# A change to a kernel

A Trainium2 kernel in raw Bass. Each change is traced through the code before it is run; then its result is given, and at the end why.

## The inputs

From the reference program:

~~~python
D_MODEL = 1024
BATCH = 1
SEQ = 256
DEPTH = 2
D_FF = 2816
CHUNK = 128
A_GROUPS = 8
A_GROUP_DIM = 128
A_WIDTH = A_GROUPS * A_GROUP_DIM
B_HEAD_DIM = 64
B_WIDTH = D_MODEL
B_HEADS = B_WIDTH // B_HEAD_DIM
DECAY_LORA = 64
AAA_LORA = 64
MV_LORA = 32
GATE_WIDTH = 2 * D_MODEL
SHIFT_WIDTH_FIRST = 3 * B_WIDTH + DECAY_LORA + AAA_LORA
SHIFT_WIDTH_REST = SHIFT_WIDTH_FIRST + MV_LORA
IN_WIDTH_FIRST = GATE_WIDTH + 2 * A_WIDTH + SHIFT_WIDTH_FIRST
IN_WIDTH_REST = GATE_WIDTH + 2 * A_WIDTH + SHIFT_WIDTH_REST
NORM_EPS = 1e-6
LN_EPS = 1e-5
GN_EPS = 64e-5
_first_inputs = first_inputs
_narrow_inputs = first_inputs
N_MIXERS = 2
HEAD_DIM = 64
FOX_HEADS = D_MODEL // HEAD_DIM
DIL_HEADS = D_MODEL // HEAD_DIM
DIL_CONFIGS = ((128, 1), (512, 4), (2048, 16))
N_DIL_GROUPS = len(DIL_CONFIGS)
ROPE_THETA = 500000.0
ROPE_DIM = HEAD_DIM // 4
Q_BLOCK = 128
EPS = 1e-6
MACARON_WEIGHT = 0.5
N_SUBLAYERS = 3
N_FOX_LAYERS = (DEPTH + 1) // 2
N_DIL_LAYERS = DEPTH // 2
def setup_inputs(seed=0):
    out = dict(first_inputs(seed))
    for name, value in second_inputs(seed + 1).items():
        if name != "x":
            out[name + "_2"] = value
    return out
def setup_inputs(seed=0):
    import zlib
    import numpy as np
    out = dict(_drawn_inputs(seed))
    spreads = {}
    factors = {'mod_b_2': 8.0,
     'norm_g_2': 8.0,
     'fox_b_f_2': 2.909,
     'fox_q_g_2': 8.0,
     'fox_k_g_2': 8.0,
     'dil_q_g_2': 8.0,
     'dil_k_g_2': 8.0}
    for name, (base, spread) in spreads.items():
        noise = np.random.default_rng([zlib.crc32(name.encode()), seed]).standard_normal(out[name].shape)
        drawn = base * np.exp(spread * noise) if base else spread * noise
        out[name] = __import__('jax').numpy.asarray(drawn.astype(out[name].dtype))
    for name, factor in factors.items():
        out[name] = (out[name] * factor).astype(out[name].dtype)
    return out
~~~

## The kernel

This version passes the check below. Parts that the changes do not touch are left out, as marked.

~~~python
import numpy as np
import concourse.bass as bass
from concourse import mybir
F32 = mybir.dt.float32
F32R = mybir.dt.float32r
I32 = mybir.dt.int32
I8 = mybir.dt.int8
ALU = mybir.AluOpType
ACT = mybir.ActivationFunctionType
AX = mybir.AxisListType
P = 128
T = 256
D = 1024
DT = D // P
# ... lines 15 to 20 left out
TPU = 16
# ... lines 22 to 77 left out
TOKENS = np.arange(T).reshape(T // 4, 4).T.reshape(T)
TILES = ([("f", 0, 0)] + [(kind, s, 0) for s in range(4) for kind in "qkv"],
# ... lines 80 to 84 left out
WIDTH = ((P, 2 * P), (4 * P, 4 * P))
MASK_AT = ((0, P), (0, 4 * P))
FILL_K = (4, 6)
def attention_steps(l):
# ... lines 89 to 130 left out
    order = ("values", "o", "turn", "probs", "logits", "copy", "gate", "gate_log", "gate_sum", "decay", "reduce", "exp",
             "scale", "root", "norm")
    halves = 2 * len(TILES[l])
# ... lines 134 to 154 left out
class Plan:
# ... lines 156 to 158 left out
        self.emptied = {"act": 0, "dve": 0}
        self.order = []
# ... lines 161 to 165 left out
    def use(self, key, engine, at_once=True):
        self.uses[key] = (len(self.order), engine)
        self.order.append(key)
        if at_once:
            self.fill(key)
            self.empty(key)
# ... lines 172 to 177 left out
    def stream(self, key, count=1):
# ... lines 179 to 189 left out
def make_plan():
    p = Plan()
    def ffn(i):
# ... lines 193 to 197 left out
        for d in range(DT // 2):
            p.use(("down", i, d), "dve")
            if i < MOD_NETWORKS:
                MOD_AT["ffn", i, MOD_FFN + d] = len(MOD_AT)
    for l in range(2):
# ... lines 203 to 209 stand in the diff
            p.use(("a", l, s), "act")
        if l:
            for s in range(4):
                p.use(("vr", l, s), "act")
        p.use(("kksum", l), "dve", at_once=False)
        for s in range(4):
            p.use(("va", l, s), "act")
# ... lines 217 to 315 left out
        elif i in (4, 6):
            p.load_units((13, 36)[(i - 4) // 2] + 4)
# ... lines 318 to 323 stand in the diff
def build_program(nc, src, out):
    sem = {}
    def signal(name):
        sem[name] = nc.alloc_semaphore(name)
        return sem[name]
    at = [nc.sbuf_base + (-nc.sbuf_base) % 64]
    def place(name, shape, dt=F32, where=None):
# ... lines 331 to 335 left out
        return nc.alloc_sbuf_tensor_at(name, list(shape), dt, offset=where)
# ... lines 337 to 346 left out
    mod = place("modulation", [P, 144])
    c_rows = place("condition_rows", [P, D])
    gain2 = place("modulated_gain", [P, 6, DT])
    gate2 = place("residual_gate", [P, 6, DT])
    one_less_ka = place("one_less_ka", [P, 2, DT])
    rstd = place("rstd", [P, T])
# ... lines 353 to 356 left out
    def over(name, shape, kb, dt=F32):
        return place(name, shape, dt, where=arena + int(kb * KB))
# ... lines 359 to 364 stand in the diff
    decay = over("decay", [P, NCH, D], 24)
    a_ = over("a", [P, DT, T], 32)
# ... lines 367 to 377 left out
    B = 78
    raw_shift = over("raw_shift", [P, 2, 2, T + 1], B)
# ... lines 380 to 436 left out
    sv = nc.alloc_psum_tensor("solve_banks", [P, 5, 512], F32)
# ... lines 438 to 442 left out
    def col(name, i=0, l=None):
        a = COL[name if l is None else (name, l)] + i
        return cols[:, a:a + 1]
    def wide(ap, n, dim=1):
        shape = list(ap.shape)
        return ap.unsqueeze(dim).to_broadcast(shape[:dim] + [n] + shape[dim:])
# ... lines 449 to 455 left out
    halves_used = signal("halves_used")
    lin_filled = signal("lin_filled")
    emptied = {"act": signal("emptied_by_act"), "dve": signal("emptied_by_dve")}
# ... lines 459 to 465 left out
    root_ready = signal("root_ready")
    h_temp_ready = signal("h_temp_ready")
# ... lines 468 to 473 stand in the diff
    c_ready = signal("c_ready")
    mixed = signal("mixed")
# ... lines 476 to 549 left out
        for key in keys:
# ... lines 551 to 589 left out
    def gu_key(n):
        return "gu", n // FT, n % FT
    def wait_filled(eng, key):
        eng.wait_ge(lin_filled, PLAN.filled[key])
        return lin[:, PLAN.uses[key][0] % 3, :]
    def wait_emptied(eng, key):
        _, engine, count = PLAN.uses[key]
        eng.wait_ge(emptied[engine], count)
    def pairs(bank):
        return bank.rearrange("p (a t) -> p a t", a=2)
    FFN_AT = {}
    for i in range(8):
        FFN_AT[i] = 2 * PLAN.unit["ffn", i]
    MIX_AT = {m: 2 * PLAN.unit["mix", m] for m in range(4)}
    OUT_AT = {m: 2 * PLAN.unit["out", m] for m in range(4)}
    HALVES = 2 * PLAN.units
    X_FROM = {1: ("down", 0), 2: ("out", 0), 3: ("down", 1), 4: ("down", 2), 5: ("out", 1), 6: ("down", 3),
              8: ("down", 4), 9: ("out", 2), 10: ("down", 5), 11: ("down", 6), 12: ("out", 3), 13: ("down", 7)}
    NORM_OF = {key: n for n, key in X_FROM.items() if n < 13}
    norm_bank = sv[:, 4, 0:T]
    def shift_of(n, c):
        l, sub = divmod(n - 7, 3)
        at_ = 72 * l + 24 * sub + c
        return mod[:, at_:at_ + 1]
    NORM_STEPS = ((0,), (1,), (2, 3), (4, 5), (6, 7))
    def pairs_left(n):
        return range({0: 4, 7: 0}.get(n, 3), 4)
    def h_out(n, part, c):
        o = h[:, part, c, :]
# ... lines 619 to 624 stand in the diff
        elif n == 7:
            eng.wait_ge(x_normed, i + 1)
        else:
            wait_emptied(eng, (*X_FROM[n], i))
    with nc.Block() as block:
        @block.sync
        def _(sp):
# ... lines 632 to 636 left out
            sp.dma_start(mod[:], src["mod_b"]).then_inc(consts_loaded, 16)
# ... lines 638 to 702 left out
        def _(act):
            steps = [0]
            next_half = [0]
            def link(ins):
                steps[0] += 1
                ins.then_inc(act_step, 1)
                act.wait_ge(act_step, steps[0])
            def keep_ahead(w, ahead=AHEAD):
                while next_half[0] <= min(w + ahead, HALVES - 1):
                    n = next_half[0]
                    item = PLAN.item_of["unit", n // 2]
                    act.wait_ge(raw_loaded[item % RAW_SLOTS], 16 * (item // RAW_SLOTS + 1))
                    if n >= SPLIT_SLOTS:
                        act.wait_ge(*half_free[n - SPLIT_SLOTS])
                    nc.scalar.activation(split[:, n % SPLIT_SLOTS, 0, :],
                                         raw[:, item % RAW_SLOTS, (n % 2) * HALF * P:(n % 2 + 1) * HALF * P],
                                         ACT.Copy).then_inc(hi_ready, 1)
                    next_half[0] += 1
# ... lines 721 to 730 left out
            def norm(n):
                if n:
# ... lines 733 to 738 stand in the diff
                    split_h(n)
            def norm_square(n, i):
                x_wait(act, n, i)
                square(("norm", n, i), x[:, 2 * i:2 * i + 2, :])
# ... lines 743 to 751 stand in the diff
                        nc.scalar.activation(h[:, 0, c:c + len(tiles), :],
                                             pieces[:, c // 2 % 2, c % 2:c % 2 + len(tiles), :], ACT.Copy)\
                            .then_inc(h_hi_ready, 1)
                    else:
                        for c in tiles:
                            ins = nc.scalar.activation(h_out(n, 0, c), h_in(n, pieces[:, c // 2 % 2, c % 2, :]),
                                                       ACT.Identity, bias=shift_of(n, c))
                        ins.then_inc(h_hi_ready, 1)
            def ffn(i):
                base = FFN_AT[i]
# ... lines 762 to 772 stand in the diff
                for d in range(4):
                    halves = down_halves(d)
                    keep_ahead(base + 2 * FT + halves[1])
                    early_square(("down", i), d)
# ... lines 777 to 795 stand in the diff
                    if s in (10, 11):
                        key_square(l, s - 10)
                keep_ahead(base + 2 * 13 - 1)
# ... lines 799 to 802 left out
                for s in range(4):
                    bank = wait_filled(act, ("a", l, s))
                    for i in range(2):
                        ins = nc.scalar.activation(a_[:, 2 * s + i, :], bank[:, i * T:(i + 1) * T], ACT.Sigmoid,
                                                   bias=col("a0", 2 * s + i, l))
                    ins.then_inc(emptied["act"], 1)
                if l:
                    for s in range(4):
# ... lines 811 to 816 left out
                        ins.then_inc(emptied["act"], 1)
# ... lines 818 to 829 left out
                for s in range(4):
                    keep_ahead(base + 2 * (17 + s) + 1, 2 if s == 3 else AHEAD)
                    if s == 1:
                        act.wait_ge(va_mean, l + 1)
                        for j in range(NCH):
                            ins = nc.scalar.activation(va_scratch[:, j, :], va[:, j, :], ACT.Square,
                                                       bias=va_stat[:, 0, j:j + 1], accum_out=va_stat[:, 1, j:j + 1])
                        link(ins)
                        nc.scalar.activation(va_stat[:, 2, :], va_stat[:, 1, :], ACT.Sqrt, scale=1.0 / D,
                                             bias=c_("ln_eps")).then_inc(va_rooted, 1)
                    if s == 3:
                        act.wait_ge(va_scaled, l + 1)
                        for j in range(NCH):
                            ins = nc.scalar.activation(va[:, j, :], va[:, j, :], ACT.Identity,
                                                       scale=va_stat[:, 2, j:j + 1], bias=va_stat[:, 3, j:j + 1])
# ... lines 845 to 944 left out
            def attention(l):
                base, out = MIX_AT[2 + l], OUT_AT[2 + l]
# ... lines 947 to 952 left out
                for step, n in ATTENTION[l]:
# ... lines 954 to 963 left out
                    elif step == "root":
# ... lines 965 to 968 left out
                        nc.scalar.activation(qk_rs[:, m % 2, :], qk_ms[:, m % 2, :], ACT.Sqrt, scale=1.0 / HD,
                                             bias=c_("norm_eps")).then_inc(qk_rooted, 1)
# ... lines 971 to 989 left out
                    elif step == "probs":
# ... lines 991 to 995 left out
                        nc.scalar.activation(pt[:, n % 2, :, 0:w], sv[:, 2:4, 0:w], ACT.Copy).then_inc(turn_read, 1)
                    elif step == "o":
                        act.wait_ge(values_done, TASKS * l + 2 * n + 2)
                        nc.scalar.activation(o_hi[:, n, :], o_bank, ACT.Copy).then_inc(o_hi_ready, 1)
# ... lines 1000 to 1002 left out
            def copy_tile(l, n):
# ... lines 1004 to 1007 left out
                if kind == "v":
                    if s >= 2:
                        act.wait_ge(values_done, TASKS * l + 4 * (s - 1))
                    nc.scalar.activation(vtok[:, s % 2, g, :, :], bank, ACT.Copy).then_inc(emptied["act"], 1)
# ... lines 1012 to 1018 left out
                nc.scalar.activation(qk_tok[:, m % 2, i, :], bank, ACT.Copy).then_inc(emptied["act"], 1)
            for i in range(4):
# ... lines 1021 to 1026 stand in the diff
                rwkv(l)
                ffn(2 * l + 1)
            norm(6)
# ... lines 1030 to 1034 left out
        def _(dve):
# ... lines 1036 to 1038 left out
            def link(ins):
                steps[0] += 1
                ins.then_inc(dve_step, 1)
                dve.wait_ge(dve_step, steps[0])
            def keep_ahead(w, ahead=AHEAD):
                while next_half[0] <= min(w + ahead, HALVES - 1):
                    n = next_half[0]
                    item = PLAN.item_of["unit", n // 2]
                    dve.wait_ge(hi_ready, n + 1)
                    V.tensor_tensor(split[:, n % SPLIT_SLOTS, 1, :],
                                    raw[:, item % RAW_SLOTS, (n % 2) * HALF * P:(n % 2 + 1) * HALF * P],
                                    split[:, n % SPLIT_SLOTS, 0, :].bitcast(F32), ALU.subtract).then_inc(lo_ready, 1)
                    next_half[0] += 1
# ... lines 1052 to 1058 stand in the diff
                if n == 6:
                    for i in range(4):
                        for c in (2 * i, 2 * i + 1):
                            ins = V.scalar_tensor_tensor(x[:, c, :], x[:, c, :], col("final_norm", c), rstd[:],
                                                         ALU.mult, ALU.mult)
                        ins.then_inc(x_normed, 1)
                    return
                m = n if n < 6 else n - 1
# ... lines 1067 to 1072 stand in the diff
                    c = tiles[0]
                    if n < 6:
                        V.tensor_tensor(h[:, 1, c:c + len(tiles), :],
                                        pieces[:, c // 2 % 2, c % 2:c % 2 + len(tiles), :],
                                        h[:, 0, c:c + len(tiles), :].bitcast(F32), ALU.subtract).then_inc(h_ready, 1)
                    else:
                        for c in tiles:
                            ins = V.scalar_tensor_tensor(h_out(n, 1, c), h_in(n, pieces[:, c // 2 % 2, c % 2, :]),
                                                         shift_of(n, c), h_out(n, 0, c).bitcast(F32),
                                                         ALU.add, ALU.subtract)
                        ins.then_inc(h_ready, 1)
            def normed(n, m, s):
                if s == 3:
                    dve.wait_ge(h_ready, 5 * m + 2)
                elif s == 4:
# ... lines 1088 to 1100 stand in the diff
                n = 2 * m + t
                if t == 0:
                    dve.wait_ge(raw_loaded[item % RAW_SLOTS], 16 * (item // RAW_SLOTS + 1))
                w = raw[:, item % RAW_SLOTS, t * D:(t + 1) * D]
                V.tensor_tensor_reduce(out=w, in0=w, in1=c_rows[:], scale=1.0, scalar=mod[:, n:n + 1], op0=ALU.mult,
                                       op1=ALU.add, accum_out=mod[:, n:n + 1]).then_inc(mod_summed, 1)
            def hidden_rest(i, j):
                n = FT * i + j
                dve.wait_ge(hidden_hi, n + 1)
                V.tensor_tensor(hidden[:, 1, j, :], product[:, n % 3, :], hidden[:, 0, j, :].bitcast(F32),
                                ALU.subtract).then_inc(hidden_ready, 1)
            def ffn(i):
                base = FFN_AT[i]
                norm(ffn_norm(i))
# ... lines 1115 to 1126 stand in the diff
                    if j:
                        hidden_rest(i, j - 1)
                hidden_rest(i, FT - 1)
# ... lines 1130 to 1138 stand in the diff
                    V.scalar_tensor_tensor(x[:, c:c + 2, :], bank, factor, x[:, c:c + 2, :], ALU.mult, ALU.add)\
                        .then_inc(emptied["dve"], 1)
                else:
                    for i in range(2):
                        o, add = x[:, c + i, :], bank[:, i, :]
                        if key[0:2] == ("out", 3):
                            o, add = o.rearrange("p (i r) -> p r i", r=4), add.rearrange("p (r i) -> p r i", r=4)
                        ins = V.scalar_tensor_tensor(o, add, gate2[:, which, c + i:c + i + 1], o, ALU.mult, ALU.add)
                    ins.then_inc(emptied["dve"], 1)
            def rwkv(l):
                base = MIX_AT[l]
                norm(3 * l + 1)
                link(V.memset(raw_shift[:, :, :, 0:1], 0.0))
# ... lines 1152 to 1157 stand in the diff
                    b = raw_shift[:, n % 2, :, :]
                    link(V.tensor_tensor(diff[:], b[:, :, 0:T], b[:, :, 1:T + 1], ALU.subtract))
# ... lines 1160 to 1176 left out
                for s in range(4):
                    bank = wait_filled(dve, ("z", l, s))
                    V.tensor_tensor(decay[:, s // 2, (s % 2) * 512:(s % 2 + 1) * 512], bank,
                                    w0_b[:, (s % 2) * 512:(s % 2 + 1) * 512], ALU.add).then_inc(emptied["dve"], 1)
                if l:
                    for s in range(4):
# ... lines 1183 to 1186 left out
                        V.tensor_tensor(vs, vs, diff[:], ALU.add).then_inc(v_done, 1)
# ... lines 1188 to 1271 left out
                for s in range(4):
                    keep_ahead(proj + 8 + 2 * s + 1)
                    w = slice(2 * s, 2 * s + 2)
                    bank = wait_filled(dve, ("pb", l, s))
                    V.tensor_tensor(diff[:], pairs(bank), gate_sig[:, 1, w, :], ALU.mult).then_inc(emptied["dve"], 1)
                    wait_emptied(dve, ("pb", l, s))
                    V.tensor_tensor(merged[:, w, :], merged[:, w, :], diff[:], ALU.add).then_inc(merged_ready, 1)
                    dve.wait_ge(merged_hi, 4 * l + s + 1)
                    V.tensor_tensor(h[:, 1, w, :], merged[:, w, :], h[:, 0, w, :].bitcast(F32), ALU.subtract)\
# ... lines 1281 to 1286 stand in the diff
                bank = wait_filled(dve, ("pa", l, s))
                wait_emptied(dve, ("gate", l, DT - 1))
                V.tensor_tensor(merged[:, w, :], pairs(bank), gate_sig[:, 0, w, :], ALU.mult)\
                    .then_inc(emptied["dve"], 1)
            def group_norm(stage, l, s):
                w = slice(2 * s, 2 * s + 2)
                o = k_[:, w, :]
                if stage == "mean":
                    wait_emptied(dve, ("y", l, 2 * s + 1))
                    bank = wait_filled(dve, ("gmean", l, s))
                    V.scalar_tensor_tensor(r_[:, w, :], pairs(bank), -1.0 / HD, r_[:, w, :], ALU.mult, ALU.add)\
                        .then_inc(emptied["dve"], 1)
                elif stage == "var":
                    bank = wait_filled(dve, ("gvar", l, s))
                    V.tensor_scalar(o, pairs(bank), 1.0 / HD, GN_EPS, ALU.mult, ALU.add).then_inc(emptied["dve"], 1)
# ... lines 1302 to 1433 left out
            def attention(l):
                base, out = MIX_AT[2 + l], OUT_AT[2 + l]
# ... lines 1436 to 1465 left out
                for step, n in ATTENTION[l]:
# ... lines 1467 to 1482 left out
                    elif step == "decay":
                        bank = wait_filled(dve, ("decay", 0))
                        V.tensor_copy(decays[:], bank[:, 0:T]).then_inc(emptied["dve"], 1)
                    elif step == "reduce":
                        m = BATCHES[0] * l + n
                        dve.wait_ge(qk_squared, 2 * m + 2)
                        V.tensor_reduce(qk_ms[:, m % 2, :], qk_squares[:].rearrange("p i (a t) -> p (i a) t", t=HD),
                                        AX.X, ALU.add).then_inc(reduced, 1)
# ... lines 1491 to 1494 left out
                    elif step == "scale":
# ... lines 1496 to 1499 left out
                        link(V.reciprocal(st[:, 6:8], st[:, 4:6]))
                        lg = logits[:, n % 2, :, 0:w]
                        V.tensor_tensor(lg, lg, st[:, 6:8].unsqueeze(2).to_broadcast([P, 2, w]), ALU.mult)\
                            .then_inc(norm_ready, 1)
                    elif step == "o":
                        dve.wait_ge(o_hi_ready, DT * l + n + 1)
                        V.tensor_tensor(o_lo[:, n, :], o_bank, o_hi[:, n, :].bitcast(F32), ALU.subtract)\
# ... lines 1507 to 1512 stand in the diff
                m = BATCHES[0] * l + n
                dve.wait_ge(qk_rooted, m + 1)
                rs = qk_rs[:, m % 2, :]
                link(V.reciprocal(rs, rs))
                wait_emptied(dve, ("tile", l, TILES[l].index(("k", s, g))))
                t = qk_tok[:, m % 2, :, :].rearrange("p i (a t) -> p (i a) t", t=HD)
                ins = V.tensor_tensor(t, t, rs.unsqueeze(2).to_broadcast([P, 4 * NCH * 2, HD]), ALU.mult)
# ... lines 1520 to 1529 left out
            def largest(l, n):
                m = TASKS * l + n
                w, at_ = WIDTH[l][n % 2], MASK_AT[l][n % 2]
# ... lines 1533 to 1537 left out
                V.tensor_tensor(lg, sv[:, 0:2, 0:w], wide(amask[:, at_:at_ + w], 2), ALU.add).then_inc(logits_read, 1)
# ... lines 1539 to 1548 left out
            def modulate(*subs):
                for w in subs:
                    a = 24 * w
                    g = COL["norm_g"] + 8 * w
# ... lines 1553 to 1560 stand in the diff
            attention(0)
            modulate(3)
            ffn(5)
# ... lines 1564 to 1569 left out
        def _(pe):
            M = nc.tensor.matmul
            def bank_for(key):
                n = PLAN.uses[key][0]
                if n >= 3:
                    wait_emptied(pe, PLAN.order[n - 3])
                return lin[:, n % 3, :]
            def half_ready(w):
                pe.wait_ge(lo_ready, w + 1)
                return split[:, w % SPLIT_SLOTS, :, :]
            def three(o, w_hi, w_lo, a_hi, a_lo, start, stop, skip=False):
                M(o, w_hi, a_hi, start=start, stop=False, skip_group_check=skip)
                M(o, w_hi, a_lo, start=False, stop=False, skip_group_check=skip)
                return M(o, w_lo, a_hi, start=False, stop=stop, skip_group_check=skip)
            def two_tiles(w, key, acts, ready=None):
                bank = bank_for(key)
                if ready is not None:
                    halves = [half_ready(w), half_ready(w + 1)]
                    for k in range(DT):
                        ready(k)
                        for i in range(2):
                            s = halves[i]
                            hi, lo = acts[i]
                            t = slice(k * P, (k + 1) * P)
                            ins = three(bank[:, i * T:(i + 1) * T], s[:, 0, t], s[:, 1, t], hi[:, k, :], lo[:, k, :],
                                        k == 0 and i == 0, k == DT - 1 and i == 1, skip=True)
                            if k == DT - 1:
                                ins.then_inc(halves_used if i == 0 else lin_filled, 1)
                    return
                for i in range(2):
                    s = half_ready(w + i)
                    hi, lo = acts[i]
                    for k in range(DT):
                        t = slice(k * P, (k + 1) * P)
                        ins = three(bank[:, i * T:(i + 1) * T], s[:, 0, t], s[:, 1, t], hi[:, k, :], lo[:, k, :],
                                    k == 0, k == DT - 1)
                    if i == 0:
                        ins.then_inc(halves_used, 1)
                ins.then_inc(lin_filled, 1)
            HH = (h[:, 0, :, :], h[:, 1, :, :])
            def tokens_major(w, key, width):
                bank = bank_for(key)
                for i in range(2):
# ... lines 1613 to 1622 left out
                            ins = M(o, a_hi, s[:, 1, m], start=False, stop=(kk_ == DT - 1 and j == NCH - 1),
                                    skip_group_check=True)
# ... lines 1625 to 1631 stand in the diff
                p = PIECE["norm", n, i]
                pe.wait_ge(squared, p + 1)
                for t in range(2):
                    ins = M(norm_bank, mean_w, pieces[:, p % 2, t, :], start=(i == 0 and t == 0),
                            stop=(i == 3 and t == 1), skip_group_check=True)
                ins.then_inc(piece_used if i < 3 else norm_summed, 1)
            def early_sums(key, d):
                if d and key in NORM_OF:
                    norm_sums(NORM_OF[key], d - 1)
            def h_wait(n):
                m = n if n < 6 else n - 1
                return lambda k: pe.wait_ge(h_ready, 5 * m + (k if k < 2 else k // 2 + 1) + 1)
            def ffn(i):
# ... lines 1645 to 1651 stand in the diff
                    bank = bank_for(("down", i, d))
                    for e in range(2):
                        for k in range(FT):
                            flat = (2 * d + e) * FT + k
                            w = base + flat // HALF
# ... lines 1657 to 1665 left out
                            if last:
                                ins.then_inc(lin_filled, 1)
                            elif flat % HALF == HALF - 1:
                                ins.then_inc(halves_used, 1)
                    early_sums(("down", i), d)
            def transposes(key, t):
# ... lines 1672 to 1676 left out
                ins.then_inc(lin_filled, 1)
            def rwkv(l):
# ... lines 1679 to 1685 stand in the diff
                    bank = bank_for(("z", l, s))
                    j = s // 2
                    M(bank, lora[0:64, 0, j * CH:(j + 1) * CH], w2a2[0:64, (s % 2) * 512:(s % 2 + 1) * 512],
                      start=True, stop=True).then_inc(lin_filled, 1)
                for s in range(4):
                    bank = bank_for(("a", l, s))
# ... lines 1692 to 1695 left out
                    ins.then_inc(lin_filled, 1)
                if l:
                    for s in range(4):
# ... lines 1699 to 1703 left out
                        ins.then_inc(lin_filled, 1)
# ... lines 1705 to 1777 left out
            def part_products(key, w, acts, i, steps):
                n = i - steps[0]
                first, last = TPU * n // len(steps), TPU * (n + 1) // len(steps)
# ... lines 1781 to 1820 left out
            def solve(stage, l, c):
# ... lines 1822 to 1836 left out
                elif stage[:5] == "score":
# ... lines 1838 to 1844 left out
                    banks = [bank_for(("score", l, c, 2 * j + hh)) for hh in range(2)]
# ... lines 1846 to 1937 left out
            def attention(l):
                base, out = MIX_AT[2 + l], OUT_AT[2 + l]
# ... lines 1940 to 2013 left out
            def logits_of(l, n):
# ... lines 2015 to 2031 left out
                else:
                    for g in range(GROUPS):
                        for hh in range(2):
                            at_ = (0, T, T + P)[g]
# ... lines 2036 to 2068 left out
def constants():
# ... lines 2070 to 2100 left out
    order = TOKENS
# ... lines 2102 to 2110 left out
def kernel(**inputs):
# ... lines 2112 to 2120 left out
    def down(w):
# ... lines 2122 to 2130 left out
    for l in range(2):
        gu = a["ffn1_w_gu"][l]
# ... lines 2133 to 2136 left out
        order = [(56, 57)] + [(32 + c, 40 + c) for c in range(8)] + [(48 + c, 49 + c) for c in range(0, 8, 2)]
# ... lines 2138 to 2145 left out
        gu = a["ffn2_w_gu"][l]
        ffn(gu[:, :FF], gu[:, FF:], a["ffn2_w_down"][l])
    for l in range(2):
        ffn(a["ffn_w_gate_2"][l, 0], a["ffn_w_up_2"][l, 0], a["ffn_w_down_2"][l, 0])
        w_in, w_o = (a["fox_w_in_2"][0], a["fox_w_out_2"][0]) if l == 0 else (a["dil_w_in_2"][0], a["dil_w_out_2"][0])
        for kind, n, g in TILES[l]:
            at_ = 3 * D if kind == "f" else 3 * D * g + D * "qkv".index(kind) + 2 * P * n
# ... lines 2153 to 2162 left out
        for name, key in (("ffn1_norm",) * 2, ("mix_norm",) * 2, ("ffn2_norm",) * 2, ("ln_g", "sgu_ln_g"),
                          ("ln_b", "sgu_ln_b"), ("a0", "rwkv_a0"), ("k_k", "rwkv_k_k"), ("k_a", "rwkv_k_a"),
                          ("gn_g", "rwkv_gn_g"), ("gn_b", "rwkv_gn_b")):
# ... lines 2166 to 2204 left out
~~~

## The check

Each version is built for the chip and then run in the instruction-level simulator with its race detector on. The run must end, and the outputs must be finite and agree with the reference within bounds. A version can fail by a data race, a semaphore race, a deadlock, NaN or inf, wrong values, a read of memory that it has not written, or a refusal by the build. The simulator fills memory that was never written with NaN and refuses most reads of bytes that still belong to an earlier tile.

## Change 1, to the kernel above

~~~diff
--- before.py
+++ after.py
@@ -203,7 +203,7 @@
         ffn(2 * l)
         p.stream(("mix", l), 37)
         for s in range(13):
-            p.use(("shift", l, s), "act")
+            p.use(("shift", l, s), "dve" if s < EARLY_UNITS else "act")
         for s in range(4):
             p.use(("z", l, s), "dve")
         for s in range(4):
@@ -318,6 +318,8 @@
     p.load_units(p.units - sum(kind == "unit" for kind, _ in p.items))
     assert p.mods == MOD_UNITS == len(MOD_AT)
     return p
+ROUGH = (0, 1, 2, 3, 4, 5, 9, 10, 12)
+EARLY_UNITS = 2
 def ffn_norm(i):
     return (0, 2, 3, 5, 7, 9, 10, 12)[i]
 PLAN = make_plan()
@@ -359,6 +361,9 @@
     hidden = over("hidden_split", [P, 2, FT, T], 0, F32R)
     silu = over("silu", [P, 3, T], 62)
     product = over("gated", [P, 3, T], 65)
+    rough = over("rough_split", [P, 2, DT, T + 2], 44.25, F32R)
+    first = over("first_units", [P, EARLY_UNITS, 2, T], 68)
+    first_bias = over("first_biases", [P, EARLY_UNITS, 2], 72)
     r_ = over("r", [P, DT, T], 0)
     k_ = over("k", [P, DT, T], 8)
     v_ = over("v", [P, DT, T], 16)
@@ -468,6 +473,10 @@
     h_hi_ready = signal("h_hi_ready")
     h_ready = signal("h_ready")
     silu_ready = signal("silu_ready")
+    rough_hi = signal("rough_hi")
+    rough_ready = signal("rough_ready")
+    first_gated = signal("first_gated")
+    gains_ready = signal("gains_ready")
     hidden_hi = signal("hidden_hi")
     hidden_ready = signal("hidden_ready")
     mod_summed = signal("mod_summed")
@@ -619,6 +628,23 @@
         return o.rearrange("p (r i) -> p i r", r=4) if n == 11 else o
     def h_in(n, t):
         return t.rearrange("p (i r) -> p i r", r=4) if n == 11 else t
+    def gain_of(n, c):
+        if n >= 7:
+            return gain2[:, n - 7, c:c + 1]
+        l, w = divmod(n, 3)
+        return col(("ffn1_norm", "mix_norm", "ffn2_norm")[w], c, l)
+    def shift_row(n):
+        l, sub = divmod(n - 7, 3)
+        at_ = 72 * l + 24 * sub
+        return mod[:, at_:at_ + DT].unsqueeze(2).to_broadcast([P, DT, 2])
+    def first_half_of(n):
+        return MIX_AT[(1, 4, 8, 11).index(n)] if n in (1, 4, 8, 11) else FFN_AT[(0, 2, 3, 5, 7, 9, 10, 12).index(n)]
+    def gated(eng, i, j):
+        if j < EARLY_UNITS and ffn_norm(i) in ROUGH:
+            eng.wait_ge(first_gated, EARLY_UNITS * FIRST_OF[i] + j + 1)
+        else:
+            wait_emptied(eng, ("gu", i, j))
+    FIRST_OF = {i: n for n, i in enumerate(i for i in range(8) if ffn_norm(i) in ROUGH)}
     def x_wait(eng, n, i):
         if n == 0:
             eng.wait_ge(x_loaded[i], 16)
@@ -733,6 +759,10 @@
                     nc.scalar.activation(table_probe[:], c_("norm_eps"), ACT.Sqrt)
                 for i in pairs_left(n):
                     norm_square(n, i)
+                if n in ROUGH:
+                    if n:
+                        rough_high(n, 3)
+                    keep_ahead(first_half_of(n))
                 act.wait_ge(norm_summed, n + 1)
                 nc.scalar.activation(rstd[:], norm_bank, ACT.Sqrt, bias=c_("norm_eps")).then_inc(root_ready, 1)
                 if n != 6:
@@ -743,9 +773,21 @@
             def early_square(key, d):
                 if d and key in NORM_OF:
                     norm_square(NORM_OF[key], d - 1)
+                    if NORM_OF[key] in ROUGH:
+                        rough_high(NORM_OF[key], d - 1)
+            def rough_high(n, i):
+                x_wait(act, n, i)
+                if n >= 7 and i == 0:
+                    act.wait_ge(gains_ready, n - 6)
+                    nc.scalar.activation(rough[:, 0, :, T:T + 2], shift_row(n), ACT.Copy)
+                for c in (2 * i, 2 * i + 1):
+                    ins = nc.scalar.activation(rough[:, 0, c, 0:T], x[:, c, :], ACT.Copy, scale=gain_of(n, c))
+                ins.then_inc(rough_hi, 1)
             def split_h(n):
                 m = n if n < 6 else n - 1
                 for s, tiles in enumerate(NORM_STEPS):
+                    if n in ROUGH and s in (2, 4):
+                        keep_ahead(first_half_of(n) + s // 2)
                     act.wait_ge(h_temp_ready, 5 * m + s + 1)
                     c = tiles[0]
                     if n < 6:
@@ -762,11 +804,17 @@
                 norm(ffn_norm(i))
                 for j in range(FT):
                     keep_ahead(base + 2 * j + 1)
-                    bank = wait_filled(act, ("gu", i, j))
                     n = FT * i + j
                     if n >= 3:
-                        wait_emptied(act, gu_key(n - 3))
-                    nc.scalar.activation(silu[:, n % 3, :], bank[:, 0:T], ACT.Silu).then_inc(silu_ready, 1)
+                        gated(act, *gu_key(n - 3)[1:])
+                    if j < EARLY_UNITS and ffn_norm(i) in ROUGH:
+                        wait_emptied(act, ("gu", i, j))
+                        bias = first_bias[:, j, 0:1] if ffn_norm(i) >= 7 else 0.0
+                        nc.scalar.activation(silu[:, n % 3, :], first[:, j, 0, :], ACT.Silu, bias=bias)\
+                            .then_inc(silu_ready, 1)
+                    else:
+                        bank = wait_filled(act, ("gu", i, j))
+                        nc.scalar.activation(silu[:, n % 3, :], bank[:, 0:T], ACT.Silu).then_inc(silu_ready, 1)
                     if j:
                         hidden_high(i, j - 1)
                 hidden_high(i, FT - 1)
@@ -777,19 +825,19 @@
                     keep_ahead(base + 2 * FT + halves[-1])
             def hidden_high(i, j):
                 n = FT * i + j
-                wait_emptied(act, ("gu", i, j))
+                gated(act, i, j)
                 nc.scalar.activation(hidden[:, 0, j, :], product[:, n % 3, :], ACT.Copy).then_inc(hidden_hi, 1)
             def rwkv(l):
                 base = MIX_AT[l]
                 norm(3 * l + 1)
                 for s in range(13):
                     keep_ahead(base + 2 * s + 1)
-                    bank = wait_filled(act, ("shift", l, s))
                     n = 13 * l + s
-                    if n >= 2:
+                    if s >= EARLY_UNITS:
+                        bank = wait_filled(act, ("shift", l, s))
                         act.wait_ge(mixed, n - 1)
-                    nc.scalar.activation(raw_shift[:, n % 2, :, 1:T + 1], pairs(bank), ACT.Copy)\
-                        .then_inc(emptied["act"], 1)
+                        nc.scalar.activation(raw_shift[:, n % 2, :, 1:T + 1], pairs(bank), ACT.Copy)\
+                            .then_inc(emptied["act"], 1)
                     if s == 1:
                         act.wait_ge(mixed, 13 * l + 1)
                         nc.scalar.activation(lora[0:64, 0, :], lora[0:64, 0, :], ACT.Tanh).then_inc(tanh_ready, 1)
@@ -1021,6 +1069,8 @@
                 norm_square(0, i)
             keep_ahead(-1, 2)
             act.wait_ge(consts_loaded, 64)
+            for i in range(4):
+                rough_high(0, i)
             nc.scalar.activation(c_rows[:], c_rows[:], ACT.Silu).then_inc(c_ready, 1)
             for l in range(2):
                 ffn(2 * l)
@@ -1052,7 +1102,24 @@
             roots = [0]
             def root_wait():
                 dve.wait_ge(root_ready, roots[0])
+            def rough_rest(n, i):
+                x_wait(dve, n, i)
+                dve.wait_ge(rough_hi, 4 * ROUGH.index(n) + i + 1)
+                if n >= 7 and i == 0:
+                    V.tensor_tensor(rough[:, 1, :, T:T + 2], shift_row(n), rough[:, 0, :, T:T + 2].bitcast(F32),
+                                    ALU.subtract)
+                for c in (2 * i, 2 * i + 1):
+                    ins = V.scalar_tensor_tensor(rough[:, 1, c, 0:T], x[:, c, :], gain_of(n, c),
+                                                 rough[:, 0, c, 0:T].bitcast(F32), ALU.mult, ALU.subtract)
+                ins.then_inc(rough_ready, 1)
+            def early_rest(key, d):
+                if d and NORM_OF.get(key) in ROUGH:
+                    rough_rest(NORM_OF[key], d - 1)
             def norm(n):
+                if n in ROUGH:
+                    for i in pairs_left(n):
+                        rough_rest(n, i)
+                    keep_ahead(first_half_of(n))
                 roots[0] += 1
                 root_wait()
                 link(V.reciprocal(rstd[:], rstd[:]))
@@ -1067,6 +1134,8 @@
                 normed(n, m, 0)
                 normed(n, m, 1)
                 for s, tiles in enumerate(NORM_STEPS):
+                    if n in ROUGH and s in (2, 4):
+                        keep_ahead(first_half_of(n) + s // 2)
                     if s and s < 4:
                         normed(n, m, s + 1)
                     dve.wait_ge(h_hi_ready, 5 * m + s + 1)
@@ -1088,13 +1157,7 @@
                     dve.wait_ge(h_ready, 5 * m + 3)
                 for c in NORM_STEPS[s]:
                     o = pieces[:, c // 2 % 2, c % 2, :]
-                    if n < 6:
-                        l, w = divmod(n, 3)
-                        name = ("ffn1_norm", "mix_norm", "ffn2_norm")[w]
-                        ins = V.scalar_tensor_tensor(o, x[:, c, :], col(name, c, l), rstd[:], ALU.mult, ALU.mult)
-                    else:
-                        ins = V.scalar_tensor_tensor(o, x[:, c, :], gain2[:, n - 7, c:c + 1], rstd[:],
-                                                     ALU.mult, ALU.mult)
+                    ins = V.scalar_tensor_tensor(o, x[:, c, :], gain_of(n, c), rstd[:], ALU.mult, ALU.mult)
                 ins.then_inc(h_temp_ready, 1)
             def mod_dot(m, t):
                 item = PLAN.item_of["mod", m]
@@ -1115,12 +1178,22 @@
                 for j in range(FT):
                     keep_ahead(base + 2 * j + 1)
                     n = FT * i + j
+                    early = j < EARLY_UNITS and ffn_norm(i) in ROUGH
+                    if early:
+                        first_unit(i, j)
                     bank = wait_filled(dve, ("gu", i, j))
                     dve.wait_ge(silu_ready, n + 1)
                     if n >= 3:
                         dve.wait_ge(hidden_ready, n - 2)
-                    V.tensor_tensor(product[:, n % 3, :], silu[:, n % 3, :], bank[:, T:2 * T], ALU.mult)\
-                        .then_inc(emptied["dve"], 1)
+                    if early and ffn_norm(i) >= 7:
+                        V.scalar_tensor_tensor(product[:, n % 3, :], first[:, j, 1, :], first_bias[:, j, 1:2],
+                                               silu[:, n % 3, :], ALU.add, ALU.mult).then_inc(first_gated, 1)
+                    elif early:
+                        V.tensor_tensor(product[:, n % 3, :], silu[:, n % 3, :], first[:, j, 1, :], ALU.mult)\
+                            .then_inc(first_gated, 1)
+                    else:
+                        V.tensor_tensor(product[:, n % 3, :], silu[:, n % 3, :], bank[:, T:2 * T], ALU.mult)\
+                            .then_inc(emptied["dve"], 1)
                     if i < MOD_NETWORKS and 0 < j <= 3 * MOD_FFN:
                         for t in MOD_SPREAD[(j - 1) % 3]:
                             mod_dot(MOD_AT["ffn", i, (j - 1) // 3], t)
@@ -1130,9 +1203,22 @@
                 for d in range(4):
                     for n, w in enumerate(down_halves(d)):
                         keep_ahead(base + 2 * FT + w)
+                        if n == 2:
+                            early_rest(("down", i), d)
                         if i < MOD_NETWORKS and n < 2:
                             mod_dot(MOD_AT["ffn", i, MOD_FFN + d], n)
                     residual(("down", i, d), 2 * d, 0.5 if i < 4 else None, (i - 4) // 2 * 3 + (i - 4) % 2 * 2)
+            def first_unit(i, j):
+                bank = wait_filled(dve, ("gu", i, j))
+                if ffn_norm(i) >= 7:
+                    banks = sv[:, 2 * j:2 * j + 2, :]
+                    V.tensor_copy(first_bias[:, j, :].unsqueeze(2), banks[:, :, T:T + 1])
+                    V.tensor_tensor(first[:, j, :, :], banks[:, :, 0:T], wide(rstd[:], 2), ALU.mult)\
+                        .then_inc(emptied["dve"], 1)
+                else:
+                    V.tensor_tensor(first[:, j, :, :], pairs(bank), wide(rstd[:], 2), ALU.mult)\
+                        .then_inc(emptied["dve"], 1)
+                wait_emptied(dve, ("gu", i, j))
             def residual(key, c, factor, which):
                 bank = pairs(wait_filled(dve, key))
                 if factor is not None:
@@ -1152,6 +1238,10 @@
                 for s in range(13):
                     keep_ahead(base + 2 * s + 1)
                     n = 13 * l + s
+                    if s < EARLY_UNITS:
+                        bank = wait_filled(dve, ("shift", l, s))
+                        V.tensor_tensor(raw_shift[:, n % 2, :, 1:T + 1], pairs(bank), wide(rstd[:], 2), ALU.mult)\
+                            .then_inc(emptied["dve"], 1)
                     wait_emptied(dve, ("shift", l, s))
                     if n:
                         dve.wait_ge(mixed, n)
@@ -1281,6 +1371,7 @@
                         .then_inc(merged_split, 1)
                 for d in range(4):
                     keep_ahead(OUT_AT[l] + 2 * d + 1)
+                    early_rest(("out", l), d)
                     residual(("out", l, d), 2 * d, 1.0, None)
             def first_product(l, s):
                 w = slice(2 * s, 2 * s + 2)
@@ -1507,6 +1598,7 @@
                             .then_inc(o_ready, 1)
                 for d in range(4):
                     keep_ahead(out + 2 * d + 1)
+                    early_rest(("out", 2 + l), d)
                     residual(("out", 2 + l, d), 2 * d, None, 3 * l + 1)
             def unit_vectors(l, n):
                 s, g = divmod(n, GROUPS_OF[l])
@@ -1553,8 +1645,9 @@
                     dve.wait_ge(mod_summed, a + 24)
                     link(V.tensor_scalar(gain2[:, w, :], mod[:, a + 8:a + 16], 1.0, None, ALU.add))
                     link(V.tensor_tensor(gain2[:, w, :], gain2[:, w, :], cols[:, g:g + 8], ALU.mult))
-                    link(V.tensor_scalar(gate2[:, w, :], mod[:, a + 16:a + 24], 1.0 if w % 3 == 1 else 0.5, None,
-                                         ALU.mult))
+                    V.tensor_scalar(gate2[:, w, :], mod[:, a + 16:a + 24], 1.0 if w % 3 == 1 else 0.5, None, ALU.mult)\
+                        .then_inc(gains_ready, 1)
+                    dve.wait_ge(gains_ready, w + 1)
             modulate(0, 1, 2)
             norm(6)
             ffn(4)
@@ -1625,7 +1718,29 @@
                     if i == 0:
                         ins.then_inc(halves_used, 1)
                 ins.then_inc(lin_filled, 1)
+            def first_tiles(w, key, n, j):
+                halves = [half_ready(w), half_ready(w + 1)]
+                if n >= 7:
+                    outs = [sv[:, 2 * j + i, 0:T + 2] for i in range(2)]
+                else:
+                    bank = bank_for(key)
+                    outs = [bank[:, i * T:(i + 1) * T] for i in range(2)]
+                order = [(i, k) for k in range(DT) for i in range(2)] if j == 0 else \
+                    [(i, k) for i in range(2) for k in range(DT)]
+                for i, k in order:
+                    if j == 0 and i == 0:
+                        if n and k == 4:
+                            norm_sums(n, 3)
+                        pe.wait_ge(rough_ready, 4 * ROUGH.index(n) + k // 2 + 1)
+                    s, o = halves[i], outs[i]
+                    t, m = slice(k * P, (k + 1) * P), o.shape[-1]
+                    ins = three(o, s[:, 0, t], s[:, 1, t], rough[:, 0, k, 0:m], rough[:, 1, k, 0:m],
+                                k == 0 and (n >= 7 or i == 0), k == DT - 1 and (n >= 7 or i == 1), skip=True)
+                    if k == DT - 1:
+                        ins.then_inc(halves_used if i == 0 else lin_filled, 1)
             def norm(n):
+                if n in ROUGH:
+                    return
                 for i in pairs_left(n):
                     norm_sums(n, i)
             def norm_sums(n, i):
@@ -1645,7 +1760,12 @@
                 base = FFN_AT[i]
                 norm(ffn_norm(i))
                 for j in range(FT):
-                    two_tiles(base + 2 * j, ("gu", i, j), (HH, HH), h_wait(ffn_norm(i)) if j == 0 else None)
+                    n = ffn_norm(i)
+                    if n in ROUGH and j < EARLY_UNITS:
+                        first_tiles(base + 2 * j, ("gu", i, j), n, j)
+                    else:
+                        two_tiles(base + 2 * j, ("gu", i, j), (HH, HH),
+                                  h_wait(n) if j == (EARLY_UNITS if n in ROUGH else 0) else None)
                 base += 2 * FT
                 pe.wait_ge(hidden_ready, FT * (i + 1) - 2)
                 for d in range(4):
@@ -1679,7 +1799,11 @@
                 base = MIX_AT[l]
                 norm(3 * l + 1)
                 for s in range(13):
-                    two_tiles(base + 2 * s, ("shift", l, s), (HH, HH), h_wait(3 * l + 1) if s == 0 else None)
+                    if s < EARLY_UNITS:
+                        first_tiles(base + 2 * s, ("shift", l, s), 3 * l + 1, s)
+                    else:
+                        two_tiles(base + 2 * s, ("shift", l, s), (HH, HH),
+                                  h_wait(3 * l + 1) if s == EARLY_UNITS else None)
                 pe.wait_ge(small_loaded, 80 * (l + 1))
                 pe.wait_ge(tanh_ready, l + 1)
                 for s in range(4):
~~~

### Trace

1. Hunks in order.
 - `make_plan`: `shift` units 0 and 1 become "dve" users, which moves both `emptied` counts.
 - `ROUGH`, `EARLY_UNITS = 2`.
 - Arena: `rough` at 44.25 KB, `first` at 68, `first_bias` at 72.
 - Four signals: `rough_hi`, `rough_ready`, `first_gated`, `gains_ready`.
 - Helpers `gain_of`, `shift_row`, `first_half_of`, `gated`, `FIRST_OF`.
 - ACT: `rough_high`, extra `keep_ahead` calls, a new silu source, shift copies 0 and 1 removed.
 - DVE: `rough_rest`, `early_rest`, `first_unit`, product from `first`, shift 0 and 1 scaled into `raw_shift`, `modulate` increments `gains_ready`.
 - PE: `first_tiles`; `norm` returns early for ROUGH; the `h_wait` unit moves from 0 to 2.

2. Arena bytes. `hidden` is 2·22·256·4 = 45056 B (FT = 2816/128 = 22), so 0 to 44 KB. `rough` is 2·8·258·4 = 16512 B, 44.25 to 60.375 KB. `silu` is 62 to 65, `product` 65 to 68, `first` 4096 B to 72 KB, `first_bias` 16 B. `raw_shift` begins at 78. Nothing printed among the FFN buffers overlaps. The rwkv and attention buffers at lines 367-377 and 380-436 are left out, so an overlap there cannot be settled; `r_`, `k_`, `v_`, `decay`, `a_` end at 40 KB.

3. Algebra. For n < 7, h = x·gain·rstd with rstd per token, so W·h = (W·(x·gain))·rstd; `wide(rstd[:], 2)` is [P,2,256] over tokens. For n >= 7, columns T and T+1 hold the shift, and `first_bias` takes W·shift from column T. Then silu(gate·rstd + bias0) and `(first + bias1) * silu` match W(h + shift). n = 12 uses x in normal order because only n == 11 permutes. `rstd` is already reciprocal, since DVE's `norm` links it before `first_unit`. Correct.

4. Operands. `ACT.Copy` with `scale=gain_of(n, c)` takes a [P,1] pointer; the Trainium skill gives ACTIVATE its scale as an immediate or per-partition pointer. `banks[:, :, T:T+1]` and `first_bias[:, j, :].unsqueeze(2)` are both [P,2,1]. Each DVE instruction in `first_unit` has at most one PSUM tensor input. For n >= 7 the matmul moving width is 258, and 258 fp32 is 1032 B, within one 2 KiB bank. All start at partition 0.

5. Start flags. Can interleaved groups clear each other? For n < 7, j = 0, only (i=0, k=0) starts; the i = 1 half finds clear bits and overwrites. At j = 1, i = 0 runs all k, then i = 1 begins without start, again on clear bits. For n >= 7 the two outputs are in separate banks 2j and 2j+1, each with its own start. `norm_sums(n, 3)` inside the loop uses bank 4 only. This agrees with the skill's PSUM page on zero regions.

6. PSUM reuse. With n >= 7 there is no `bank_for`; who else touches `sv` banks 0 to 3? In attention, logits (0:2), and turn and probs (2:4). Unit j=0 of ffn(5) waits `rough_ready`, incremented by DVE after x from `out`, which depends on all `o`, hence on the logits reads and on the turn reads that fed the values. For n = 10 the `rough_ready` increment follows ffn(5)'s `first_unit` on DVE. The skipped lin slots stay consistent: the next user waits for `emptied` of ("gu", i, 0), and DVE emptied the older residual keys earlier in its own order. DVE reads banks 0,1 while PE writes 2,3. No conflict.

7. Counts. `rough_hi` and `rough_ready` each gain 4 per norm; n = 1 gives 5..8, n = 12 (index 8) gives 33..36. Per norm, pairs 0..2 come from `early_*` at d = 1..3 and pair 3 from `norm`; n = 0 has `pairs_left` = range(4, 4), and would then lack DVE's `rough_rest` entirely?

8. Test of that. `pairs_left(n)` is `range({0: 4, 7: 0}.get(n, 3), 4)`, empty for n = 0. ACT gets an explicit loop `for i in range(4): rough_high(0, i)`. DVE `norm(0)` does `for i in pairs_left(n): rough_rest(n, i)`, which runs zero times. The other DVE callers are `early_rest`, with `NORM_OF` keys for n from 1 to 12. Is there a separate `rough_rest(0, i)` call in the DVE body? The hunk that ends the DVE body shows `modulate(0, 1, 2)`, `norm(6)`, `ffn(4)` with only the `gains_ready` edit, and every added DVE line is in the diff. None calls `rough_rest(0, ...)`. Undiffed lines cannot call a function that did not exist before.

9. Consequence. PE in ffn(0), `first_tiles` with n = 0, j = 0, k = 0: `pe.wait_ge(rough_ready, 4 * 0 + 0 + 1)`, so value 1. DVE in ffn(0) calls `norm(0)`: no `rough_rest`, then `keep_ahead(0)`, `root_wait`. n = 0's sums come from elsewhere on PE, since `norm` returns at once and `if n and k == 4` excludes 0. After h is split, DVE reaches `first_unit(0, 0)`: `wait_filled(dve, ("gu", 0, 0))`. That needs PE's j = 0 unit, which needs `rough_ready >= 1`.

10. Can any increment of `rough_ready` precede? The first one would come from `early_rest(("down", 0), 1)` for n = 1, after DVE's whole gu loop, hence after `first_unit(0, 0)`. So PE waits for DVE and DVE for PE.

11. Did n = 0's sums depend on `norm(0)` on PE? Old `norm(0)` also looped over an empty range, so they stand outside, in left-out lines. ACT's counterpart, printed in the hunk, is `norm_square(0, i)` before `consts_loaded`. If the old sums were in fact absent the root would never come either; both roads end in a stall, not in data.

12. Could the low part at n = 0 be supplied by another signal? `rough_ready` appears only in its declaration, in `rough_rest` and in `first_tiles`. No.

13. Remaining places. `gains_ready` reaches w + 1, and n = 9 needs 3, given by `modulate(0, 1, 2)`; n = 12 needs 6, and the placement of `modulate(5)` is left out. `first_gated`: `FIRST_OF` maps 0,1,2,3,5,6,7 to 0..6, two each, consistent. `raw_shift` units 0 and 1 now have a DVE writer after its own earlier reads, and ACT from s = 2 waits `mixed, n - 1`. These close.

14. Weighing. The missing DVE low half for n = 0 holds on every schedule and is met at the first matmul unit of ffn(0), ahead of any arena overlap. PE stands at `rough_ready >= 1`, DVE at the first `gu` fill, ACT at `emptied` of the same unit. The forecast is a hang, unless a caller escapes the printed diff.

Verdict before the run: it deadlocks (chance of passing: 4 in 100).

### Result

The version deadlocked.

~~~text
DeadlockException: Deadlock detected!
simulate(): machine quiescent with 56 timeline(s) still parked — deadlock:
  core 0 I-1140: parked on SemWait { wait: SyncWait { sync_type: semaphore, id: 109, ant_name: Some("small_loaded"), wait_mode: sem_ge_imm, wait_value: Some(80), wait_reg: None }, receive_overhead_ns: 35 }
  core 0 I-11789: parked on SemWait { wait: SyncWait { sync_type: semaphore, id: 129, ant_name: Some("rough_ready"), wait_mode: sem_ge_imm, wait_value: Some(1), wait_reg: None }, receive_overhead_ns: 29 }
[cut]
~~~

## Trying a fix

Steps 8 to 10 found it: I-11789 is parked on `rough_ready` at 1, the first wait for norm 0. The `small_loaded` wait at 80 of I-1140 is likely downstream; the message is cut. DVE's `norm` must supply all four low pairs for norm 0.

~~~diff
--- before.py
+++ after.py
@@ -1118,5 +1118,5 @@
             def norm(n):
                 if n in ROUGH:
-                    for i in pairs_left(n):
+                    for i in pairs_left(n) if n else range(4):
                         rough_rest(n, i)
                     keep_ahead(first_half_of(n))
~~~

DVE now raises `rough_ready` to 4 before ffn(0)'s first unit, and norm 1 continues at 5. Each `rough_rest(0, i)` follows `rough_hi`, which ACT raises after `consts_loaded`, so `x` and the gains are present. Other norms keep their counts. Hidden risks are the unprinted arena users beside `rough`, the placement of `modulate(5)` before norm 12, and the bank reuse in `sv`. These make a pass only somewhat more likely than not. Chance of passing: 62 in 100.

The patched version passed the check.

The pass confirms that norm 0 lacked only its low halves on DVE. The patch cures the fault: the four missing pairs are now written as well as signalled, and other norms keep their ranges. It gives up no part of the change, and the printed code shows no other place to mend. That the `small_loaded` wait was downstream fits the pass; the tie was a guess. The patched version was not run on a chip.

## Why change 1 failed

The rule comes from the code: a wait whose first possible increment stands behind that same wait never passes. Before the change, the first unit waited on `h_ready` through `h_wait`, and DVE's `norm` raises that for norm 0 too, without `pairs_left`. A chip would hang as well; the Trainium skill's hang page names unsatisfiable semaphore waits as a cause of hangs.

The trace in hindsight. The forecast before the run was right. Steps 8 to 10 decided it: the empty range for n = 0, the lack of another caller of `rough_rest`, and the cycle between PE and DVE. The message confirms the PE wait of step 9; its printed part does not show where DVE and ACT stood. Steps 9 and 14 place DVE at the first `gu` fill and ACT at its `emptied` without checking the added `keep_ahead(first_half_of(n) + s // 2)`. `AHEAD` and `SPLIT_SLOTS` are left out, so ACT could stop there on `half_free` and DVE on `hi_ready`, which would still be a wait on PE. Steps 2, 11 and 13 rest partly on left-out lines: the other arena buffers, the sums for n = 0, and where `modulate` runs for sublayer 5. The patched version keeps those lines unchanged, so its pass settles those doubts for the simulator only.

To carry over. When a change adds a per-block producer behind a helper that returns a range, evaluate that range for every block, the first included, on every engine, and check that each engine's half of a two-engine handshake has a call for that block which does not stand behind the wait that it must release.
